# A change to a kernel

A Trainium2 kernel in Tile. Each change is traced through the code before it is run; then its result is given, and at the end why.

## The inputs

From the reference program:

~~~python
D_MODEL = 1024
BATCH = 1
SEQ = 512
DEPTH = 2
D_MIX = D_MODEL
MLA_HEADS = 8
QK_NOPE_DIM = 64
QK_ROPE_DIM = 32
V_HEAD_DIM = 64
Q_LORA_RANK = 256
KV_LORA_RANK = 128
MLA_WIDTH = MLA_HEADS * V_HEAD_DIM
ROPE_THETA = 10000.0
Q_BLOCK = 128
SSM_WIDTH = D_MIX - MLA_WIDTH
SSM_GROUP = 16
SSM_GROUPS = SSM_WIDTH // SSM_GROUP
SSM_STATE = 64
DT_MIN = 0.001
DT_MAX = 0.1
IN_WIDTH = Q_LORA_RANK + KV_LORA_RANK + QK_ROPE_DIM + SSM_WIDTH
MEM_LEN = 256
X_HEADS = 4
X_HEAD_DIM = D_MODEL // X_HEADS
D_FF = -(-8 * D_MODEL // (3 * 256)) * 256
EPS = 1e-6
kernel_name = 'hybrid_mla_s5_memory_decoder'
~~~

The reference program's inputs, by name, type and shape:

~~~text
x: float32 [1, 512, 1024]
mem: float32 [1, 256, 1024]
positions: int32 [1, 512]
norm_mix_g: float32 [2, 1024]
w_in: float32 [2, 1024, 928]
q_norm_g: float32 [2, 256]
w_uq: float32 [2, 256, 768]
kv_norm_g: float32 [2, 128]
w_ukv: float32 [2, 128, 1024]
ssm_lambda_re: float32 [2, 32, 64]
ssm_lambda_im: float32 [2, 32, 64]
ssm_log_dt: float32 [2, 32]
ssm_b_re: float32 [2, 32, 64, 16]
ssm_b_im: float32 [2, 32, 64, 16]
ssm_c_re: float32 [2, 32, 16, 64]
ssm_c_im: float32 [2, 32, 16, 64]
ssm_d: float32 [2, 512]
ssm_w_glu: float32 [2, 512, 512]
ssm_b_glu: float32 [2, 512]
attn_out_g: float32 [2, 512]
ssm_out_g: float32 [2, 512]
w_out: float32 [2, 1024, 1024]
norm_x_g: float32 [2, 1024]
mem_norm_g: float32 [2, 1024]
w_xq: float32 [2, 1024, 1024]
w_xkv: float32 [2, 1024, 2048]
w_xo: float32 [2, 1024, 1024]
norm_ffn_g: float32 [2, 1024]
w_gate: float32 [2, 1024, 2816]
w_up: float32 [2, 1024, 2816]
w_down: float32 [2, 2816, 1024]
final_norm_g: float32 [1024]
~~~

## The kernel

This version passes the check below. Parts that the changes do not touch are left out, as marked.

~~~python
import math
from contextlib import ExitStack
import numpy as np
import concourse.bass as bass
import concourse.tile as tile
from concourse import mybir
from concourse._compat import with_exitstack
F32 = mybir.dt.float32
F32R = mybir.dt.float32r
I32 = mybir.dt.int32
AF = mybir.ActivationFunctionType
ALU = mybir.AluOpType
PSUM = bass.MemoryType.PSUM
DRAM = bass.MemoryType.DRAM
DM, S, L, MEM = 1024, 512, 2, 256
H, NOPE, ROPE, VD = 8, 64, 32, 64
QR, KVR = 256, 128
G, GC, ST = 32, 16, 64
DFF = 2816
NFF = DFF // 128
XH, XD = 4, 256
EPS = 1e-6
THETA = 10000.0
T = 8
NJ = S // T
KT = DM // 128
COLS = {}
# ... lines 28 to 31 left out
    _c += _w
NCOL = _c
CID, CMASK, CE, CE16, CROPE = 0, 128, 256, 384, 400
NCONST = 416
MAGIC = 12582912.0
TWO_PI = 2.0 * math.pi
PI_A = 6.28125
PI_B = float(np.float32(np.floor((TWO_PI - PI_A) * 2.0 ** 21) / 2.0 ** 21))
PI_C = TWO_PI - PI_A - PI_B
PI_LIM = 3.1415925
FF_CHUNKS = ((0, 8), (8, 7), (15, 7))
# ... lines 43 to 46 left out
def lay_out(v):
# ... lines 48 to 51 left out
    out["pos"] = np.tile(v["positions"].reshape(1, S), (128, 1))
    const = np.zeros((128, NCONST), np.float32)
# ... lines 54 to 56 left out
    const[:64, CE:CE + 128] = (r[:64, None] % 32 == r[None, :] % 32)
    const[:, CE16:CE16 + 16] = (r[:, None] % 16 == r[None, :16])
    freqs = np.float32(THETA) ** (-np.arange(0, ROPE, 2, dtype=np.float32) / np.float32(ROPE))
    for base, c in ((0, CROPE), (64, CROPE + 4)):
        for i in range(64):
            p = base + i
            const[p, c] = freqs[i % 16]
            const[p, c + 1] = -1.0 if i < 32 else 0.0
            const[p, c + 2] = 0.0 if i < 32 else (-1.0 if i % 32 < 16 else 1.0)
            const[p, c + 3] = math.pi / 2 if i < 32 else 0.0
    out["const"] = const
    def col(a):
        return a.reshape(L, -1, 128).transpose(0, 2, 1)
# ... lines 70 to 73 left out
    def state(a):
        return a.reshape(L, G // 2, 2 * ST).transpose(0, 2, 1)
    ldt = np.broadcast_to(v["ssm_log_dt"][:, :, None], (L, G, ST))
    def mat(a):
        return a.reshape(L, G // 2, 2 * ST, GC).transpose(0, 2, 1, 3).reshape(L, 128, (G // 2) * GC)
# ... lines 79 to 115 left out
class Trunk:
    def __init__(self, ctx, tc, A, out, depth=L, dbg=None):
        self.tc, self.nc, self.A, self.out, self.dbg = tc, tc.nc, A, out, dbg or {}
        self.sb = ctx.enter_context(tc.tile_pool(name="sb", bufs=1))
        self.ps = ctx.enter_context(tc.tile_pool(name="ps", bufs=1, space=PSUM))
        self.dr = ctx.enter_context(tc.tile_pool(name="dr", bufs=1, space=DRAM))
        self.depth = depth
        self.n = 0
    BUFS = {"raw": 2, "whi": 2, "wlo": 2, "hi": 20, "lo": 20, "tmp": 6, "R": 4, "s5b": 6, "s5w": 3, "P": 2,
            "mm": 4, "s": 2, "t": 2, "sm": 8, "stat": 4, "sc": 3}
    def t(self, shape, tag, dtype=F32, name=None):
        self.n += 1
        return self.sb.tile(list(shape), dtype, tag=tag, name=name or f"{tag}{self.n}", bufs=self.BUFS.get(tag, 1))
    def p(self, tag):
        self.n += 1
        return self.ps.tile([128, 512], F32, tag=tag, name=f"{tag}{self.n}", bufs=self.BUFS[tag])
    def dram(self, shape, name):
        return self.dr.tile(list(shape), F32, tag=name, name=name)
    def load_w(self, ap):
        nc, width = self.nc, ap.shape[-1]
        raw = self.t([128, 1024], "raw")
        hi = self.t([128, 1024], "whi", F32R)
        lo = self.t([128, 1024], "wlo", F32R)
        raw, hi, lo = raw[:, :width], hi[:, :width], lo[:, :width]
# ... lines 140 to 143 left out
    def mm3(self, ps, pairs):
        n = len(pairs)
        for i, ((wh, wl), (xh, xl)) in enumerate(pairs):
            self.nc.tensor.matmul(ps, wh, xh, start=i == 0, stop=False)
            self.nc.tensor.matmul(ps, wh, xl, start=False, stop=False)
            last = self.nc.tensor.matmul(ps, wl, xh, start=False, stop=i == n - 1)
        return last
    def after(self, ins, dep):
        if dep is not None:
            self.tc.add_manual_dep(ins.ins, dep.ins.name,
# ... lines 154 to 156 left out
    def slot(self):
        return self.t([128, 512], "hi", F32R), self.t([128, 512], "lo", F32R)
    def split(self, src, scale=None, out=None, lo_eng=None, dep=None):
        nc = self.nc
        eng = lo_eng or nc.vector
        hi, lo = out or self.slot()
        if scale is None:
            a = nc.scalar.activation(hi, src, AF.Copy)
            b = eng.tensor_tensor(lo, src, hi.bitcast(F32), ALU.subtract)
        else:
            a = nc.scalar.activation(hi, src, AF.Copy, scale=scale)
            b = eng.scalar_tensor_tensor(lo, src, scale, hi.bitcast(F32), ALU.mult, ALU.subtract)
        self.after(a, dep)
        self.after(b, dep)
        return hi, lo
    def load_w_slots(self, ap):
        raw = self.t([128, 1024], "raw")
        width = ap.shape[-1]
        self.nc.sync.dma_start(raw[:, :width], ap)
        return [self.split(raw[:, c:c + 512]) for c in range(0, width, 512)]
    def stats(self, tiles, dim, bcast=True, add_eng=None):
        nc = self.nc
        n = tiles[0].shape[-1]
        nb = n // 128
        acc = self.t([128, 512], "tmp")[:, :n]
        for i, x in enumerate(tiles):
            if i == 0:
                nc.scalar.activation(acc, x, AF.Square)
            else:
                sq = self.t([128, 512], "tmp")[:, :n]
                nc.scalar.activation(sq, x, AF.Square)
                (add_eng or nc.gpsimd).tensor_tensor(acc, acc, sq, ALU.add)
        ps = self.p("t")
        for b in range(nb):
            nc.tensor.matmul(ps[:, b:b + 1], acc[:, b * 128:(b + 1) * 128], self.ones[:, 0:1], start=True, stop=True)
        ms = self.t([128, 4], "stat")[:, :nb]
        nc.vector.tensor_scalar(ms, ps[:, :nb], 1.0 / dim, EPS, ALU.mult, ALU.add)
        col = self.t([128, 4], "stat")[:, :nb]
        nc.gpsimd.tensor_tensor(col, ms, self.mhalf[:, :nb], ALU.pow)
        if not bcast:
            return col, None
        dg = self.t([128, 4, 128], "tmp")[:, :nb]
        nc.vector.tensor_tensor(dg, self.ident.unsqueeze(1).to_broadcast([128, nb, 128]),
                                col.unsqueeze(2).to_broadcast([128, nb, 128]), ALU.mult)
        ps2 = self.p("t")[:, :n]
        nc.tensor.matmul(ps2, self.ones, dg.rearrange("p a b -> p (a b)"), start=True, stop=True)
        R = self.t([128, 512], "R")[:, :n]
        nc.scalar.activation(R, ps2, AF.Copy)
        return col, R
    def setup(self):
        nc, A = self.nc, self.A
# ... lines 208 to 225 left out
        nc.scalar.activation(self.maskr, c[:, CMASK:CMASK + 128], AF.Copy)
    def rope_tables(self):
        nc, c = self.nc, self.c
        pos = self.t([128, 512], "tmp", I32)
        nc.sync.dma_start(pos, self.A["pos"])
        posf = self.t([128, 512], "tmp")
        nc.vector.tensor_copy(posf, pos)
        self.base = []
        for par, c0, r0 in ((0, CROPE + 4, 64), (1, CROPE, 0)):
            b = self.t([128, 512], f"base{par}")
            rr = slice(r0, r0 + 64)
            nc.vector.memset(b[64 - r0:128 - r0], 1.0)
            ang = self.t([128, 512], "tmp")
            nc.vector.tensor_scalar(ang[rr], posf[rr], c[rr, c0:c0 + 1], None, ALU.mult)
            red = self.reduce(ang[rr], self.t([128, 512], "tmp")[rr], self.t([128, 512], "tmp")[rr])
            ab = self.t([128, 512], "tmp")[rr]
            nc.vector.scalar_tensor_tensor(ab, red, -1.0, red, ALU.mult, ALU.max)
            nc.vector.tensor_scalar(ab, ab, c[rr, c0 + 1:c0 + 2], c[rr, c0 + 3:c0 + 4], ALU.mult, ALU.add)
            nc.vector.scalar_tensor_tensor(ab, red, c[rr, c0 + 2:c0 + 3], ab, ALU.mult, ALU.add)
            nc.scalar.activation(b[rr], ab, AF.Sin)
            self.base.append(b)
    def load_h(self, src, split=False):
        self.hs = []
        for b in range(2):
            ht = self.t([128, 4, S], "s5b")
            if split:
                for k in range(4):
                    self.nc.sync.dma_start(ht[:, k], src[4 * b + k])
            else:
                self.nc.sync.dma_start(ht, src[4 * b:4 * b + 4].rearrange("k p t -> p k t"))
            self.hs += [ht[:, k] for k in range(4)]
    def reduce(self, ang, k, r):
        nc = self.nc
        nc.vector.tensor_scalar(k, ang, 1.0 / TWO_PI, MAGIC, ALU.mult, ALU.add)
        nc.vector.tensor_scalar(k, k, MAGIC, None, ALU.subtract)
        nc.vector.scalar_tensor_tensor(r, k, -PI_A, ang, ALU.mult, ALU.add)
        nc.vector.scalar_tensor_tensor(r, k, -PI_B, r, ALU.mult, ALU.add)
        nc.vector.scalar_tensor_tensor(r, k, -PI_C, r, ALU.mult, ALU.add)
        nc.vector.tensor_scalar(r, r, PI_LIM, -PI_LIM, ALU.min, ALU.max)
        return r
    def mem_stats(self):
        nc = self.nc
        acc = self.t([128, 512], "tmp")[:, :MEM]
        for k in range(KT):
            if k % 2 == 0:
                mem = self.t([128, 2, MEM], "tmp")
                nc.sync.dma_start(mem, self.A["memT"][k:k + 2].rearrange("k p m -> p k m"))
            if k == 0:
                nc.scalar.activation(acc, mem[:, 0, :], AF.Square)
            else:
                sq = self.t([128, 512], "tmp")[:, :MEM]
                nc.scalar.activation(sq, mem[:, k % 2, :], AF.Square)
                nc.gpsimd.tensor_tensor(acc, acc, sq, ALU.add)
        ps = self.p("t")
        for b in range(2):
            nc.tensor.matmul(ps[:, b:b + 1], acc[:, b * 128:(b + 1) * 128], self.ones[:, 0:1], start=True, stop=True)
        ms = self.t([128, 4], "stat")[:, :2]
        nc.vector.tensor_scalar(ms, ps[:, :2], 1.0 / DM, EPS, ALU.mult, ALU.add)
        self.mcol = self.t([128, 2], "mcol")
        nc.gpsimd.tensor_tensor(self.mcol, ms, self.mhalf[:, :2], ALU.pow)
        dg = self.t([128, 4, 128], "tmp")[:, :2]
        nc.vector.tensor_tensor(dg, self.ident.unsqueeze(1).to_broadcast([128, 2, 128]),
                                self.mcol.unsqueeze(2).to_broadcast([128, 2, 128]), ALU.mult)
        ps2 = self.p("t")[:, :MEM]
        nc.tensor.matmul(ps2, self.ones, dg.rearrange("p a b -> p (a b)"), start=True, stop=True)
        self.mR = self.t([128, MEM], "mR")
        nc.scalar.activation(self.mR, ps2, AF.Copy)
    def s5_params(self, l):
        nc, V, P = self.nc, self.nc.vector, self.nc.gpsimd
        slot = self.t([128, 2048], "s5b")
# ... lines 296 to 305 left out
        Bre, Bim, Cre, Cim = (pk[:, 48 + i * 256:48 + (i + 1) * 256].rearrange("p (q c) -> p q c", c=16)
                              for i in range(4))
# ... lines 308 to 312 left out
        k, r, ab, sn, cs = sl(), sl(), sl(), sl(), sl()
# ... lines 314 to 319 left out
        Q = slot2[:, :960].rearrange("p (q w) -> p q w", q=4)
        pw = slot2[:, 960:1536].rearrange("p (x t q) -> p x t q", x=4, t=9)
        Pre, Pim, Are, Aim = pw[:, 0], pw[:, 1], pw[:, 2], pw[:, 3]
        t1, t2 = sl(4), sl(4)
# ... lines 324 to 360 left out
        Bbr, Bbi = bb[:, 0], bb[:, 1]
        def f(x):
            return x.unsqueeze(2).to_broadcast([128, 16, 16])
        w = self.t([128, 16, 16], "tmp")
        V.tensor_tensor(Bbr, f(fr), Bre, ALU.mult)
        V.tensor_tensor(w, f(fi), Bim, ALU.mult)
        V.tensor_tensor(Bbr, Bbr, w, ALU.subtract)
        w = self.t([128, 16, 16], "tmp")
        V.tensor_tensor(Bbi, f(fr), Bim, ALU.mult)
        V.tensor_tensor(w, f(fi), Bre, ALU.mult)
        V.tensor_tensor(Bbi, Bbi, w, ALU.add)
        nCim = Cim
        V.tensor_scalar(nCim, Cim, -1.0, None, ALU.mult)
        bd = self.t([128, 2, 16, 2, 16], "s5b")
# ... lines 375 to 377 left out
            P.tensor_copy(bd[rr, :, :, g2, :], bb[rr])
        dBT, dCA, dQ = self.dram([2, 4, 128, 512], f"dBT{l}"), self.dram([2, 4, 128, 512], f"dCA{l}"), \
            self.dram([512, 240], f"dQ{l}")
        psK = self.p("t")
        n = 0
        for q in range(4):
            qs = slice(4 * q, 4 * q + 4)
            def pb(x, lo, m):
                return x[:, lo:lo + m, qs].rearrange("p t q -> p q t").unsqueeze(3).to_broadcast([128, 4, m, 16])
            def cb(x, m):
                return x[:, qs, :].unsqueeze(2).to_broadcast([128, 4, m, 16])
            for ri in range(2):
                E = V if ri == 0 else P
                bt = self.t([128, 4, 8, 16], "tmp")
                tt = self.t([128, 4, 8, 16], "tmp")
                x, y, op = (Bbr, Bbi, ALU.subtract) if ri == 0 else (Bbi, Bbr, ALU.add)
                self.bmul(E, bt, Pre, 0, 8, x, qs)
                self.bmul(E, tt, Pim, 0, 8, y, qs)
                E.tensor_tensor(bt, bt, tt, op)
                pt = self.p("t")
                for i in range(4):
                    nc.tensor.transpose(pt[:, i * 128:(i + 1) * 128], bt[:, i].rearrange("p a b -> p (a b)"),
                                        self.ident)
                bs = self.t([128, 512], "s5w")
                nc.scalar.activation(bs, pt, AF.Copy)
                nc.sync.dma_start(dBT[ri, q], bs)
            cas = []
            for ri in range(2):
                E = V if ri == 0 else P
                ca = self.t([128, 4, 9, 16], "tmp")
                tt = self.t([128, 4, 9, 16], "tmp")
                x, y, op = (Cre, nCim, ALU.add) if ri == 0 else (nCim, Cre, ALU.subtract)
                self.bmul(E, ca, Pre, 0, 9, x, qs)
                self.bmul(E, tt, Pim, 0, 9, y, qs)
                E.tensor_tensor(ca, ca, tt, op)
                nc.sync.dma_start(dCA[ri, q].rearrange("p (q c) -> p q c", q=4),
                                  ca.rearrange("p q t c -> p q (t c)")[:, :, 16:144])
                cas.append(ca)
            for i in range(4):
                for ri in range(2):
                    nc.tensor.matmul(psK[32 * i:32 * i + 32, q * 128:(q + 1) * 128],
                                     bd[:, ri, 4 * q + i].rearrange("p a b -> p (a b)"),
                                     cas[ri][:, i, 0:8].rearrange("p t c -> p (t c)"),
                                     start=ri == 0, stop=ri == 1)
        P.memset(Q[:, :, 0:112], 0.0)
        nc.scalar.activation(Q[:, :, 112:240], psK.rearrange("p (q c) -> p q c", q=4), AF.Copy)
        e16 = self.c[:, CE16:CE16 + 16]
# ... lines 425 to 427 left out
        sa = self.t([128, 2, 9, 16], "s5A")
        V.tensor_copy(sa, pw[:, 2:4])
        self.s5 = (dBT, dCA, dQ, sa)
    def bmul(self, E, out, pw, lo, m, x, qs):
        E.tensor_tensor(out, pw[:, lo:lo + m, qs].rearrange("p t q -> p q t").unsqueeze(3).to_broadcast([128, 4, m, 16]),
                        x[:, qs, :].unsqueeze(2).to_broadcast([128, 4, m, 16]), ALU.mult)
    def g(self, l, name, k):
        o, w = COLS[name]
        return self.gn[:, l, o + k:o + k + 1]
    def normed(self, l, name):
        hs = self.hs
        _, R = self.stats(hs, DM)
        return [self.split(hs[k], self.g(l, name, k)) for k in range(KT)], R
    def mm_block(self, ap, X, ps, m=128):
        hi, lo = self.load_w(ap)
        self.mm3(ps, [((hi[:, k * m:(k + 1) * m], lo[:, k * m:(k + 1) * m]), X[k]) for k in range(len(X))])
    def in_proj(self, l):
        nc, A = self.nc, self.A
        X, R = self.normed(l, "mix")
# ... lines 447 to 460 left out
    def in_proj2(self, l, X, R):
        nc, A = self.nc, self.A
        ps = self.p("mm")
        self.mm_block(A["w_ckv"][l, 0], X, ps)
        ckv = self.t([128, 512], "tmp")
        nc.vector.tensor_tensor(ckv, ps, R, ALU.mult)
        self.kvcol, self.kvR = self.stats([ckv], KVR)
        self.ckv = self.split(ckv, self.g(l, "kv", 0))
        ps = self.p("mm")[:64]
        self.mm_block(A["w_kr"][l, 0], X, ps, 64)
        kr = self.t([128, 512], "tmp")[:64]
        nc.vector.tensor_tensor(kr, ps, R[:64], ALU.mult)
        nc.vector.tensor_tensor(kr, kr, self.base[1][:64], ALU.mult)
        ps = self.p("t")
        nc.tensor.matmul(ps, self.c[:64, CE:CE + 128], kr, start=True, stop=True)
        self.krot = self.t([128, 512], "tmp")
        nc.scalar.activation(self.krot, ps, AF.Copy)
        cqs = []
        self.cq = []
        for m in range(2):
            ps = self.p("mm")
            self.mm_block(A["w_cq"][l, m], X, ps)
            cq = self.t([128, 512], "tmp")
            nc.vector.tensor_tensor(cq, ps, R, ALU.mult)
            cqs.append(cq)
            self.cq.append(self.split(cq, self.g(l, "q", m)))
        _, Rq = self.stats(cqs, QR, add_eng=nc.vector)
        self.Rq = []
        for par in range(2):
            r = self.t([128, 512], "R")
            nc.vector.scalar_tensor_tensor(r, Rq, (NOPE + ROPE) ** -0.5, self.base[par], ALU.mult, ALU.mult)
            self.Rq.append(r)
    def mla_prep(self, l):
        nc, A = self.nc, self.A
        krh, krl = self.split(self.krot)
        wk, wv = self.load_w_slots(A["w_ukv"][l])
        vs = []
        for tb in range(4):
            ps = self.p("mm")
            ts = slice(tb * 128, (tb + 1) * 128)
            self.mm3(ps, [((self.ckv[0][:, ts], self.ckv[1][:, ts]), wv)])
            vs.append(self.split(ps, self.kvcol[:, tb:tb + 1]))
        a_all = self.t([128, 4, 512], "s5b")
        a_out = [a_all[:, k] for k in range(4)]
        self.mla_state = (krh, krl, wk, vs, a_out)
        self.done = []
        return a_out
    def mla_pair(self, l, pairs):
        nc, A = self.nc, self.A
        krh, krl, wk, vs, a_out = self.mla_state
        for pair in pairs:
            (wq,) = self.load_w_slots(A["w_uq"][l, pair])
            ps = self.p("mm")
            cs = slice(pair * 128, (pair + 1) * 128)
            self.mm3(ps, [((wk[0][:, cs], wk[1][:, cs]), self.ckv)])
            kf = self.t([128, 512], "tmp")
            nc.vector.tensor_tensor(kf, ps, self.kvR, ALU.mult)
            outs = []
            for par in range(2):
                hd = pair * 2 + par
                dep = self.done[hd - 2] if hd >= 2 else None
                nr = slice(64 * par, 64 * par + 64)
                rr = slice(64 - 64 * par, 128 - 64 * par)
                kh, kl = self.slot()
# ... lines 525 to 544 left out
                for I in range(2):
# ... lines 546 to 554 left out
                    for b in range(I + 1):
# ... lines 556 to 563 left out
                        T_ = self.slot()
# ... lines 565 to 570 left out
                            nc.tensor.matmul(o, vh, ph, start=kb == 0, stop=False)
                            nc.tensor.matmul(o, vh, pl, start=False, stop=False)
                            last = nc.tensor.matmul(o, vl, ph, start=False, stop=kb == i1)
                self.done.append(last)
                outs.append(po)
            a = a_out[pair]
            nc.scalar.activation(a[0:64], outs[0][0:64], AF.Copy)
            nc.vector.tensor_copy(a[64:128], outs[1][64:128])
    def softmax(self, ps):
        nc = self.nc
        n = ps.shape[-1]
        st = self.t([128, 4], "sm")
        nc.vector.tensor_reduce(st[:, 0:1], ps, mybir.AxisListType.X, ALU.max, negate=True)
        p = self.t([128, 512], "P")[:, :n]
        nc.scalar.activation(p, ps, AF.Exp, bias=st[:, 0:1], accum_out=st[:, 1:2])
        nc.vector.reciprocal(st[:, 2:3], st[:, 1:2])
        nc.vector.tensor_scalar(p, p, st[:, 2:3], None, ALU.mult)
        return p
    def s5_scan(self, l):
        nc, V, P = self.nc, self.nc.vector, self.nc.gpsimd
        dBT, dCA, dQ, sa = self.s5
        X = self.t([128, 2, 16, 8, 8], "s5b")
        Xf = X.rearrange("p r q a b -> p r q (a b)")
        for hf in range(2):
            for ri in range(2):
                ps = self.p("s")
                for qq in range(2):
                    q = hf * 2 + qq
                    w = self.t([128, 512], "s5w")
                    nc.sync.dma_start(w, dBT[ri, q])
                    for i in range(4):
                        for g2 in range(2):
                            nc.tensor.matmul(ps[g2 * 64:g2 * 64 + 64, (qq * 4 + i) * 64:(qq * 4 + i + 1) * 64],
                                             w[:, i * 128 + g2 * 64:i * 128 + g2 * 64 + 64],
                                             self.U2[:, (q * 4 + i) * 2 + g2, :], start=True, stop=True)
                nc.scalar.activation(Xf[:, ri, hf * 8:hf * 8 + 8], ps.rearrange("p (q j) -> p q j", j=64), AF.Copy)
        Are, Aim = sa[:, 0], sa[:, 1]
        nAim = self.t([128, 9, 16], "nAim")
        V.tensor_scalar(nAim, Aim, -1.0, None, ALU.mult)
        def step(dst, src, k, nj):
            t1 = self.t([128, 2, 16, 8], "sc")[:, :, :, :nj]
            t2 = self.t([128, 2, 16, 8], "sc")[:, :, :, :nj]
            def c(x):
                return x[:, k].unsqueeze(2).to_broadcast([128, 16, nj])
            for ri in range(2):
                V.tensor_tensor(t1[:, ri], src[:, ri], c(Are), ALU.mult)
            V.tensor_tensor(t2[:, 0], src[:, 1], c(nAim), ALU.mult)
            V.tensor_tensor(t2[:, 1], src[:, 0], c(Aim), ALU.mult)
            V.tensor_tensor(t1, t1, t2, ALU.add)
            V.tensor_tensor(dst, dst, t1, ALU.add)
        for i in range(1, 8):
            step(X[:, :, :, :, i], X[:, :, :, :, i - 1], 1, 8)
        Sj = self.t([128, 2, 16, 8], "Sj")
        V.memset(Sj[:, :, :, 0:1], 0.0)
        V.tensor_copy(Sj[:, :, :, 1:8], X[:, :, :, 0:7, 7])
        for J in range(1, 7):
            step(Sj[:, :, :, J + 1:J + 2], Sj[:, :, :, J:J + 1], 8, 1)
        W = self.t([128, 2, 16, 8, 8], "s5b")
        def ab(x, ps):
            return x[:, 0:8, ps].rearrange("p i q -> p q i").unsqueeze(2).to_broadcast([128, 8, 8, 8])
        def sb(x):
            return x.unsqueeze(3).to_broadcast([128, 8, 8, 8])
        for hf in range(2):
            hs = slice(hf * 8, hf * 8 + 8)
            for ri, (c2, E) in enumerate(((nAim, V), (Aim, P))):
                t2 = self.t([128, 8, 8, 8], "tmp")
                E.tensor_tensor(W[:, ri, hs], ab(Are, hs), sb(Sj[:, ri, hs]), ALU.mult)
                E.tensor_tensor(t2, ab(c2, hs), sb(Sj[:, 1 - ri, hs]), ALU.mult)
                E.tensor_tensor(W[:, ri, hs], W[:, ri, hs], t2, ALU.add)
                E.tensor_tensor(W[:, ri, hs, :, 1:8], W[:, ri, hs, :, 1:8], X[:, ri, hs, :, 0:7], ALU.add)
        self.W = W.rearrange("p r q a b -> p r q (a b)")
    def s5_m0(self, l):
        nc = self.nc
        dQ = self.s5[2]
        qv = dQ.rearrange("(g c) w -> c g w", c=16)
        self.m0 = []
        for hf in range(2):
            m0 = self.t([128, 16, 128], "s5b")
            for b in range(8):
                nc.sync.dma_start(m0[b * 16:(b + 1) * 16], qv[:, hf * 16:hf * 16 + 16, b * 16:b * 16 + 128])
            self.m0.append(m0)
    def s5_y(self, l):
        nc = self.nc
        dBT, dCA, dQ, sa = self.s5
        y = self.t([128, 32, 64], "s5b")
        dy = [self.dram([128, 16, 64], f"dy{l}_{i}") for i in range(2)]
        yv = y.rearrange("p (q g) j -> p q g j", g=2)
        for half in range(2):
            pss = [self.p("s") for _ in range(2)]
            for qq in range(2):
                q = half * 2 + qq
                ca = []
                for ri in range(2):
                    w = self.t([128, 512], "s5w")
                    nc.sync.dma_start(w, dCA[ri, q])
                    ca.append(w)
                if True:
                    for i in range(4):
                        o = [ps[:, (qq * 4 + i) * 64:(qq * 4 + i + 1) * 64] for ps in pss]
                        for ri in range(2):
                            for g2 in range(2):
                                rr = slice(g2 * 64, g2 * 64 + 64)
                                nc.tensor.matmul(o[g2], ca[ri][rr, i * 128:(i + 1) * 128],
                                                 self.W[rr, ri, q * 4 + i, :], start=ri == 0, stop=False)
                        for g2 in range(2):
                            gi = i * 2 + g2
                            nc.tensor.matmul(o[g2], self.m0[half][:, qq * 8 + gi, :], self.U2[:, q * 8 + gi, :],
                                             start=False, stop=True)
            for g2 in range(2):
                nc.scalar.activation(yv[:, half * 8:half * 8 + 8, g2, :],
                                     pss[g2].rearrange("p (q j) -> p q j", j=64), AF.Copy)
            gs = slice(half * 16, half * 16 + 16)
            nc.sync.dma_start(dy[half], y[:, gs])
            if half == 0:
                yS = self.t([128, 4, 8, 64], "s5b")
            for g8 in range(8):
                nc.sync.dma_start(yS[g8 * 16:(g8 + 1) * 16, half * 2:half * 2 + 2],
                                  dy[half].rearrange("(s c) (t g) j -> g c t s j", c=16, g=8)[g8])
        Gs = []
        for k in range(4):
            gl = self.t([128, 512], "tmp")
            nc.scalar.activation(gl, yS[:, k].rearrange("p s j -> p (s j)"), AF.Gelu_apprx_tanh)
            Gs.append(self.split(gl))
        self.yS, self.Gs = yS, Gs
    def s5_glu(self, l):
        nc, yS, Gs = self.nc, self.yS, self.Gs
        so_all = self.t([128, 4, 512], "s5b")
        s_out = [so_all[:, k] for k in range(4)]
        for half in range(2):
            wh, wl = self.load_w(self.A["w_glu"][l, half])
            for mm in range(2):
                m = half * 2 + mm
                ps = self.p("mm")
                self.mm3(ps, [((wh[:, mm * 512 + k * 128:mm * 512 + (k + 1) * 128],
                                wl[:, mm * 512 + k * 128:mm * 512 + (k + 1) * 128]), Gs[k]) for k in range(4)])
                sg = self.t([128, 512], "tmp")
                nc.scalar.activation(sg, ps, AF.Sigmoid, bias=self.g(l, "bglu", m))
                so = s_out[m]
                nc.vector.tensor_tensor(so.rearrange("p (j s) -> p s j", s=8), yS[:, m],
                                        sg.rearrange("p (s j) -> p s j", s=8), ALU.mult)
        return s_out
    def memg(self, l):
        nc = self.nc
        X = []
        for k in range(0, KT, 2):
            mem = self.t([128, 2, MEM], "tmp")
            nc.sync.dma_start(mem, self.A["memT"][k:k + 2].rearrange("k p m -> p k m"))
            hi, lo = self.slot()
            for j in range(2):
                cs = slice(j * 256, (j + 1) * 256)
                self.split(mem[:, j], self.g(l, "mem", k + j), out=(hi[:, cs], lo[:, cs]))
                X.append((hi[:, cs], lo[:, cs]))
        return X
    def xk_part(self, l):
        X = self.memg(l)
        self.xk = self.t([128, KT, MEM], "xk")
        for m in range(KT):
            ps = self.p("mm")[:, :MEM]
            self.mm_block(self.A["w_xk"][l, m], X, ps)
            self.nc.vector.tensor_tensor(self.xk[:, m], ps, self.mR, ALU.mult)
# ... lines 731 to 745 left out
    def residual(self, ps, m, spill=None):
        self.nc.vector.tensor_tensor(self.hs[m], ps, self.hs[m], ALU.add)
        if spill is not None:
            self.nc.sync.dma_start(spill[m], self.hs[m])
    def mix_out(self, l, a_out, s_out):
        nc = self.nc
        X = []
        self.load_h(self.A["xT"] if l == 0 else self.dh)
        for tiles, name in ((s_out, "ssm"), (a_out, "attn")):
            _, R = self.stats(tiles, 512)
# ... lines 756 to 764 left out
    def cross(self, l):
        nc, A = self.nc, self.A
        X, R = self.normed(l, "x")
# ... lines 768 to 772 left out
            nc.vector.scalar_tensor_tensor(qf, ps, XD ** -0.5, R, ALU.mult, ALU.mult)
            qs_.append(self.split(qf))
        O = []
        done = []
        mg = self.memg(l)
        for hd in range(XH):
            dep = done[hd - 2] if hd >= 2 else None
            K = self.split(self.xk[:, 2 * hd:2 * hd + 2, :].rearrange("p k m -> p (k m)"), lo_eng=nc.gpsimd, dep=dep)
            pts = []
            for i2 in range(2):
                ps = self.p("s")
# ... lines 784 to 811 left out
            for dt in range(2):
                ps = self.p("mm")
                c0 = (hd % 2) * 256 + dt * 128
                for i2 in range(2):
                    ms = [slice(mb * 256, (mb + 1) * 256) for mb in range(2)]
                    last = self.mm3(ps[:, ms[i2]], [
                        ((vsp[mb][0][:, c0:c0 + 128], vsp[mb][1][:, c0:c0 + 128]),
                         (pts[i2][0][:, ms[mb]], pts[i2][1][:, ms[mb]])) for mb in range(2)])
                of = self.t([128, 512], "tmp")
                nc.vector.tensor_copy(of, ps)
                O.append(self.split(of))
            done.append(last)
        for m in range(KT):
            ps = self.p("mm")
            self.mm_block(A["w_xo"][l, m], O, ps)
            self.residual(ps, m)
    def ffn(self, l):
        nc, A = self.nc, self.A
        if l + 1 < self.depth:
            self.dh = self.dram([KT, 128, S], f"dh{l}")
        X, R = self.normed(l, "ffn")
        for ci, (k0, nk) in enumerate(FF_CHUNKS):
            Ys = []
            for m in range(k0, k0 + nk):
                pg = self.p("mm")
                self.mm_block(A["w_gate"][l, m], X, pg)
                gf = self.t([128, 512], "tmp")
                nc.vector.tensor_tensor(gf, pg, R, ALU.mult)
                nc.scalar.activation(gf, gf, AF.Silu)
                pu = self.p("mm")
                self.mm_block(A["w_up"][l, m], X, pu)
                uf = self.t([128, 512], "tmp")
                nc.vector.tensor_tensor(uf, pu, R, ALU.mult)
                nc.gpsimd.tensor_tensor(uf, uf, gf, ALU.mult)
                Ys.append(self.split(uf))
            for m in range(KT):
                ps = self.p("mm")
                self.mm_block(A[f"w_down{ci}"][l, m], Ys, ps)
                self.residual(ps, m, self.dh if ci == len(FF_CHUNKS) - 1 and l + 1 < self.depth else None)
    def final(self):
        nc = self.nc
        hs = self.hs
        _, R = self.stats(hs, DM)
        for k in range(KT):
            nc.vector.scalar_tensor_tensor(hs[k], hs[k], self.fin[:, k:k + 1], R, ALU.mult, ALU.mult)
            nc.sync.dma_start(self.out[k], hs[k])
    def run(self):
        self.setup()
        for l in range(self.depth):
            X, R = self.in_proj(l)
            if l == 0:
                self.rope_tables()
                self.s5_params(0)
            self.s5_m0(l)
            self.in_proj2(l, X, R)
            a_out = self.mla_prep(l)
            self.s5_scan(l)
            self.s5_y(l)
            self.mla_pair(l, (0, 1))
            s_out = self.s5_glu(l)
            self.mla_pair(l, (2, 3))
            if l == 0:
                self.mem_stats()
            self.xk_part(l)
            self.mix_out(l, a_out, s_out)
            self.cross(l)
            if l + 1 < self.depth:
                self.s5_params(l + 1)
            self.ffn(l)
        self.final()
@with_exitstack
def trunk(ctx: ExitStack, tc: tile.TileContext, A: dict, out: bass.AP, depth: int = L):
    Trunk(ctx, tc, A, out, depth).run()
def kernel(**inputs):
# ... lines 886 to 889 left out
    A = {n: nc.dram_tensor(n, a.shape, mybir.dt.from_np(a.dtype), kind="ExternalInput").ap() for n, a in arrays.items()}
    out = nc.dram_tensor("outT", (KT, 128, S), F32, kind="ExternalOutput").ap()
# ... lines 892 to 896 left out
~~~

## The check

Each version is built for the chip and then run in the instruction-level simulator with its race detector on. The run must end, and the outputs must be finite and agree with the reference within bounds. A version can fail by a data race, a semaphore race, a deadlock, NaN or inf, wrong values, a read of memory that it has not written, or a refusal by the build. The simulator fills memory that was never written with NaN and refuses most reads of bytes that still belong to an earlier tile. Tile gives a tile its slot at its first write; tiles of one tag take their slots in the order in which the code first writes them, while other ready work may be reordered; a deadlock over slots is found when the kernel is built. The race detector takes semaphore waits and drains, with what follows from them, as order. Queue order serves between TensorE's matmuls and transposes, except in the row-tile case below; on another engine it does not order a compute instruction's write after an earlier compute instruction's read, whatever the distance. It also counts as data races, when nothing orders them, two engines on one PSUM bank and 32-partition quadrant, reads included; two matmuls from different row tiles of one tiling mode into one bank and quadrant; and two Pool instructions in which different Q7 cores both read or both write the same 16 partitions, the cores being counted from each operand's start partition. A wait on an engine's compute instruction covers its earlier compute instructions. Most reads of SBUF or PSUM bytes last written under another tensor's name are refused, padding included.

## Change 1, to the kernel above

~~~diff
--- before.py
+++ after.py
@@ -32,7 +32,7 @@
     _c += _w
 NCOL = _c
 CID, CMASK, CE, CE16, CROPE = 0, 128, 256, 384, 400
-NCONST = 416
+NCONST = 404
 MAGIC = 12582912.0
 TWO_PI = 2.0 * math.pi
 PI_A = 6.28125
@@ -57,13 +57,11 @@
     const[:64, CE:CE + 128] = (r[:64, None] % 32 == r[None, :] % 32)
     const[:, CE16:CE16 + 16] = (r[:, None] % 16 == r[None, :16])
     freqs = np.float32(THETA) ** (-np.arange(0, ROPE, 2, dtype=np.float32) / np.float32(ROPE))
-    for base, c in ((0, CROPE), (64, CROPE + 4)):
-        for i in range(64):
-            p = base + i
-            const[p, c] = freqs[i % 16]
-            const[p, c + 1] = -1.0 if i < 32 else 0.0
-            const[p, c + 2] = 0.0 if i < 32 else (-1.0 if i % 32 < 16 else 1.0)
-            const[p, c + 3] = math.pi / 2 if i < 32 else 0.0
+    for p in range(128):
+        i = p % 64
+        const[p, CROPE:CROPE + 4] = (freqs[i % 16], -1.0 if i < 32 else 0.0,
+                                     0.0 if i < 32 else (-1.0 if i % 32 < 16 else 1.0),
+                                     math.pi / 2 if i < 32 else 0.0)
     out["const"] = const
     def col(a):
         return a.reshape(L, -1, 128).transpose(0, 2, 1)
@@ -121,7 +119,7 @@
         self.dr = ctx.enter_context(tc.tile_pool(name="dr", bufs=1, space=DRAM))
         self.depth = depth
         self.n = 0
-    BUFS = {"raw": 2, "whi": 2, "wlo": 2, "hi": 20, "lo": 20, "tmp": 6, "R": 4, "s5b": 6, "s5w": 3, "P": 2,
+    BUFS = {"raw": 2, "whi": 2, "wlo": 2, "hi": 20, "lo": 20, "tmp": 5, "tmps": 2, "R": 4, "s5b": 6, "s5w": 3, "P": 2,
             "mm": 4, "s": 2, "t": 2, "sm": 8, "stat": 4, "sc": 3}
     def t(self, shape, tag, dtype=F32, name=None):
         self.n += 1
@@ -174,16 +172,16 @@
         width = ap.shape[-1]
         self.nc.sync.dma_start(raw[:, :width], ap)
         return [self.split(raw[:, c:c + 512]) for c in range(0, width, 512)]
-    def stats(self, tiles, dim, bcast=True, add_eng=None):
+    def stats(self, tiles, dim, add_eng=None, tag="tmp"):
         nc = self.nc
         n = tiles[0].shape[-1]
         nb = n // 128
-        acc = self.t([128, 512], "tmp")[:, :n]
+        acc = self.t([128, 512], tag)[:, :n]
         for i, x in enumerate(tiles):
             if i == 0:
                 nc.scalar.activation(acc, x, AF.Square)
             else:
-                sq = self.t([128, 512], "tmp")[:, :n]
+                sq = self.t([128, 512], tag)[:, :n]
                 nc.scalar.activation(sq, x, AF.Square)
                 (add_eng or nc.gpsimd).tensor_tensor(acc, acc, sq, ALU.add)
         ps = self.p("t")
@@ -193,9 +191,7 @@
         nc.vector.tensor_scalar(ms, ps[:, :nb], 1.0 / dim, EPS, ALU.mult, ALU.add)
         col = self.t([128, 4], "stat")[:, :nb]
         nc.gpsimd.tensor_tensor(col, ms, self.mhalf[:, :nb], ALU.pow)
-        if not bcast:
-            return col, None
-        dg = self.t([128, 4, 128], "tmp")[:, :nb]
+        dg = self.t([128, 4, 128], tag)[:, :nb]
         nc.vector.tensor_tensor(dg, self.ident.unsqueeze(1).to_broadcast([128, nb, 128]),
                                 col.unsqueeze(2).to_broadcast([128, nb, 128]), ALU.mult)
         ps2 = self.p("t")[:, :n]
@@ -226,23 +222,21 @@
         nc.scalar.activation(self.maskr, c[:, CMASK:CMASK + 128], AF.Copy)
     def rope_tables(self):
         nc, c = self.nc, self.c
-        pos = self.t([128, 512], "tmp", I32)
+        pos = self.t([128, 512], "tmps", I32)
         nc.sync.dma_start(pos, self.A["pos"])
-        posf = self.t([128, 512], "tmp")
+        w = self.t([128, 4, 512], "s5b")
+        posf, ang, k, r = (w[:, i] for i in range(4))
         nc.vector.tensor_copy(posf, pos)
+        nc.vector.tensor_scalar(ang, posf, c[:, CROPE:CROPE + 1], None, ALU.mult)
+        self.reduce(ang, k, r)
+        nc.vector.scalar_tensor_tensor(ang, r, -1.0, r, ALU.mult, ALU.max)
+        nc.vector.tensor_scalar(ang, ang, c[:, CROPE + 1:CROPE + 2], c[:, CROPE + 3:CROPE + 4], ALU.mult, ALU.add)
+        nc.vector.scalar_tensor_tensor(ang, r, c[:, CROPE + 2:CROPE + 3], ang, ALU.mult, ALU.add)
         self.base = []
-        for par, c0, r0 in ((0, CROPE + 4, 64), (1, CROPE, 0)):
-            b = self.t([128, 512], f"base{par}")
-            rr = slice(r0, r0 + 64)
+        for r0 in (64, 0):
+            b = self.t([128, 512], f"base{r0}")
             nc.vector.memset(b[64 - r0:128 - r0], 1.0)
-            ang = self.t([128, 512], "tmp")
-            nc.vector.tensor_scalar(ang[rr], posf[rr], c[rr, c0:c0 + 1], None, ALU.mult)
-            red = self.reduce(ang[rr], self.t([128, 512], "tmp")[rr], self.t([128, 512], "tmp")[rr])
-            ab = self.t([128, 512], "tmp")[rr]
-            nc.vector.scalar_tensor_tensor(ab, red, -1.0, red, ALU.mult, ALU.max)
-            nc.vector.tensor_scalar(ab, ab, c[rr, c0 + 1:c0 + 2], c[rr, c0 + 3:c0 + 4], ALU.mult, ALU.add)
-            nc.vector.scalar_tensor_tensor(ab, red, c[rr, c0 + 2:c0 + 3], ab, ALU.mult, ALU.add)
-            nc.scalar.activation(b[rr], ab, AF.Sin)
+            nc.scalar.activation(b[r0:r0 + 64], ang[r0:r0 + 64], AF.Sin)
             self.base.append(b)
     def load_h(self, src, split=False):
         self.hs = []
@@ -265,16 +259,16 @@
         return r
     def mem_stats(self):
         nc = self.nc
-        acc = self.t([128, 512], "tmp")[:, :MEM]
+        acc = self.t([128, 512], "tmps")[:, :MEM]
         for k in range(KT):
             if k % 2 == 0:
-                mem = self.t([128, 2, MEM], "tmp")
+                mem = self.t([128, 2, MEM], "tmps")
                 nc.sync.dma_start(mem, self.A["memT"][k:k + 2].rearrange("k p m -> p k m"))
             if k == 0:
                 nc.scalar.activation(acc, mem[:, 0, :], AF.Square)
             else:
-                sq = self.t([128, 512], "tmp")[:, :MEM]
-                nc.scalar.activation(sq, mem[:, k % 2, :], AF.Square)
+                sq = mem[:, k % 2, :]
+                nc.scalar.activation(sq, sq, AF.Square)
                 nc.gpsimd.tensor_tensor(acc, acc, sq, ALU.add)
         ps = self.p("t")
         for b in range(2):
@@ -283,7 +277,7 @@
         nc.vector.tensor_scalar(ms, ps[:, :2], 1.0 / DM, EPS, ALU.mult, ALU.add)
         self.mcol = self.t([128, 2], "mcol")
         nc.gpsimd.tensor_tensor(self.mcol, ms, self.mhalf[:, :2], ALU.pow)
-        dg = self.t([128, 4, 128], "tmp")[:, :2]
+        dg = self.t([128, 4, 128], "tmps")[:, :2]
         nc.vector.tensor_tensor(dg, self.ident.unsqueeze(1).to_broadcast([128, 2, 128]),
                                 self.mcol.unsqueeze(2).to_broadcast([128, 2, 128]), ALU.mult)
         ps2 = self.p("t")[:, :MEM]
@@ -361,11 +355,11 @@
         Bbr, Bbi = bb[:, 0], bb[:, 1]
         def f(x):
             return x.unsqueeze(2).to_broadcast([128, 16, 16])
-        w = self.t([128, 16, 16], "tmp")
+        w = self.t([128, 16, 16], "tmps")
         V.tensor_tensor(Bbr, f(fr), Bre, ALU.mult)
         V.tensor_tensor(w, f(fi), Bim, ALU.mult)
         V.tensor_tensor(Bbr, Bbr, w, ALU.subtract)
-        w = self.t([128, 16, 16], "tmp")
+        w = self.t([128, 16, 16], "tmps")
         V.tensor_tensor(Bbi, f(fr), Bim, ALU.mult)
         V.tensor_tensor(w, f(fi), Bre, ALU.mult)
         V.tensor_tensor(Bbi, Bbi, w, ALU.add)
@@ -378,47 +372,45 @@
             P.tensor_copy(bd[rr, :, :, g2, :], bb[rr])
         dBT, dCA, dQ = self.dram([2, 4, 128, 512], f"dBT{l}"), self.dram([2, 4, 128, 512], f"dCA{l}"), \
             self.dram([512, 240], f"dQ{l}")
-        psK = self.p("t")
-        n = 0
         for q in range(4):
             qs = slice(4 * q, 4 * q + 4)
-            def pb(x, lo, m):
-                return x[:, lo:lo + m, qs].rearrange("p t q -> p q t").unsqueeze(3).to_broadcast([128, 4, m, 16])
-            def cb(x, m):
-                return x[:, qs, :].unsqueeze(2).to_broadcast([128, 4, m, 16])
             for ri in range(2):
                 E = V if ri == 0 else P
-                bt = self.t([128, 4, 8, 16], "tmp")
-                tt = self.t([128, 4, 8, 16], "tmp")
+                bt = self.t([128, 4, 8, 16], "s5w")
+                tt = self.t([128, 4, 8, 16], "tmps")
                 x, y, op = (Bbr, Bbi, ALU.subtract) if ri == 0 else (Bbi, Bbr, ALU.add)
                 self.bmul(E, bt, Pre, 0, 8, x, qs)
                 self.bmul(E, tt, Pim, 0, 8, y, qs)
                 E.tensor_tensor(bt, bt, tt, op)
-                pt = self.p("t")
+                pt = self.p("s")
                 for i in range(4):
                     nc.tensor.transpose(pt[:, i * 128:(i + 1) * 128], bt[:, i].rearrange("p a b -> p (a b)"),
                                         self.ident)
                 bs = self.t([128, 512], "s5w")
                 nc.scalar.activation(bs, pt, AF.Copy)
                 nc.sync.dma_start(dBT[ri, q], bs)
+        psK = self.p("s")
+        for q in range(4):
+            qs = slice(4 * q, 4 * q + 4)
             cas = []
             for ri in range(2):
                 E = V if ri == 0 else P
-                ca = self.t([128, 4, 9, 16], "tmp")
-                tt = self.t([128, 4, 9, 16], "tmp")
+                ca = self.t([128, 4, 8, 16], "s5w")
+                tt = self.t([128, 4, 8, 16], "tmps")
                 x, y, op = (Cre, nCim, ALU.add) if ri == 0 else (nCim, Cre, ALU.subtract)
-                self.bmul(E, ca, Pre, 0, 9, x, qs)
-                self.bmul(E, tt, Pim, 0, 9, y, qs)
+                self.bmul(E, ca, Pre, 1, 8, x, qs)
+                self.bmul(E, tt, Pim, 1, 8, y, qs)
                 E.tensor_tensor(ca, ca, tt, op)
-                nc.sync.dma_start(dCA[ri, q].rearrange("p (q c) -> p q c", q=4),
-                                  ca.rearrange("p q t c -> p q (t c)")[:, :, 16:144])
+                nc.sync.dma_start(dCA[ri, q], ca.rearrange("p q t c -> p (q t c)"))
                 cas.append(ca)
             for i in range(4):
-                for ri in range(2):
-                    nc.tensor.matmul(psK[32 * i:32 * i + 32, q * 128:(q + 1) * 128],
-                                     bd[:, ri, 4 * q + i].rearrange("p a b -> p (a b)"),
-                                     cas[ri][:, i, 0:8].rearrange("p t c -> p (t c)"),
-                                     start=ri == 0, stop=ri == 1)
+                o = psK[32 * i:32 * i + 32, q * 128:(q + 1) * 128]
+                for t0, t1 in ((0, 1), (1, 8)):
+                    for ri in range(2):
+                        rhs = (Cre, nCim)[ri][:, 4 * q + i] if t0 == 0 else \
+                            cas[ri][:, i, 0:7].rearrange("p t c -> p (t c)")
+                        nc.tensor.matmul(o[:, t0 * 16:t1 * 16], bd[:, ri, 4 * q + i].rearrange("p a b -> p (a b)"),
+                                         rhs, start=ri == 0, stop=ri == 1)
         P.memset(Q[:, :, 0:112], 0.0)
         nc.scalar.activation(Q[:, :, 112:240], psK.rearrange("p (q c) -> p q c", q=4), AF.Copy)
         e16 = self.c[:, CE16:CE16 + 16]
@@ -503,22 +495,22 @@
         a_all = self.t([128, 4, 512], "s5b")
         a_out = [a_all[:, k] for k in range(4)]
         self.mla_state = (krh, krl, wk, vs, a_out)
-        self.done = []
         return a_out
-    def mla_pair(self, l, pairs):
+    def mla_head(self, l, hd):
         nc, A = self.nc, self.A
         krh, krl, wk, vs, a_out = self.mla_state
-        for pair in pairs:
-            (wq,) = self.load_w_slots(A["w_uq"][l, pair])
+        pair, par = hd // 2, hd % 2
+        if par == 0:
+            (self.wq,) = self.load_w_slots(A["w_uq"][l, pair])
             ps = self.p("mm")
             cs = slice(pair * 128, (pair + 1) * 128)
             self.mm3(ps, [((wk[0][:, cs], wk[1][:, cs]), self.ckv)])
-            kf = self.t([128, 512], "tmp")
-            nc.vector.tensor_tensor(kf, ps, self.kvR, ALU.mult)
-            outs = []
-            for par in range(2):
-                hd = pair * 2 + par
-                dep = self.done[hd - 2] if hd >= 2 else None
+            self.kf = self.t([128, 512], "tmp")
+            nc.vector.tensor_tensor(self.kf, ps, self.kvR, ALU.mult)
+        wq, kf = self.wq, self.kf
+        if True:
+            if True:
+                dep = None
                 nr = slice(64 * par, 64 * par + 64)
                 rr = slice(64 - 64 * par, 128 - 64 * par)
                 kh, kl = self.slot()
@@ -571,11 +563,11 @@
                             nc.tensor.matmul(o, vh, ph, start=kb == 0, stop=False)
                             nc.tensor.matmul(o, vh, pl, start=False, stop=False)
                             last = nc.tensor.matmul(o, vl, ph, start=False, stop=kb == i1)
-                self.done.append(last)
-                outs.append(po)
-            a = a_out[pair]
-            nc.scalar.activation(a[0:64], outs[0][0:64], AF.Copy)
-            nc.vector.tensor_copy(a[64:128], outs[1][64:128])
+                a = a_out[pair]
+                if par == 0:
+                    nc.scalar.activation(a[0:64], po[0:64], AF.Copy)
+                else:
+                    nc.vector.tensor_copy(a[64:128], po[64:128])
     def softmax(self, ps):
         nc = self.nc
         n = ps.shape[-1]
@@ -586,9 +578,9 @@
         nc.vector.reciprocal(st[:, 2:3], st[:, 1:2])
         nc.vector.tensor_scalar(p, p, st[:, 2:3], None, ALU.mult)
         return p
-    def s5_scan(self, l):
-        nc, V, P = self.nc, self.nc.vector, self.nc.gpsimd
-        dBT, dCA, dQ, sa = self.s5
+    def s5_v(self, l):
+        nc = self.nc
+        dBT = self.s5[0]
         X = self.t([128, 2, 16, 8, 8], "s5b")
         Xf = X.rearrange("p r q a b -> p r q (a b)")
         for hf in range(2):
@@ -604,6 +596,10 @@
                                              w[:, i * 128 + g2 * 64:i * 128 + g2 * 64 + 64],
                                              self.U2[:, (q * 4 + i) * 2 + g2, :], start=True, stop=True)
                 nc.scalar.activation(Xf[:, ri, hf * 8:hf * 8 + 8], ps.rearrange("p (q j) -> p q j", j=64), AF.Copy)
+        self.X = X
+    def s5_scan(self, l):
+        nc, V, P = self.nc, self.nc.vector, self.nc.gpsimd
+        sa, X = self.s5[3], self.X
         Are, Aim = sa[:, 0], sa[:, 1]
         nAim = self.t([128, 9, 16], "nAim")
         V.tensor_scalar(nAim, Aim, -1.0, None, ALU.mult)
@@ -633,7 +629,7 @@
         for hf in range(2):
             hs = slice(hf * 8, hf * 8 + 8)
             for ri, (c2, E) in enumerate(((nAim, V), (Aim, P))):
-                t2 = self.t([128, 8, 8, 8], "tmp")
+                t2 = self.t([128, 8, 8, 8], "tmps")
                 E.tensor_tensor(W[:, ri, hs], ab(Are, hs), sb(Sj[:, ri, hs]), ALU.mult)
                 E.tensor_tensor(t2, ab(c2, hs), sb(Sj[:, 1 - ri, hs]), ALU.mult)
                 E.tensor_tensor(W[:, ri, hs], W[:, ri, hs], t2, ALU.add)
@@ -686,12 +682,15 @@
             for g8 in range(8):
                 nc.sync.dma_start(yS[g8 * 16:(g8 + 1) * 16, half * 2:half * 2 + 2],
                                   dy[half].rearrange("(s c) (t g) j -> g c t s j", c=16, g=8)[g8])
+        self.yS = yS
+    def s5_gelu(self, l):
+        nc, yS = self.nc, self.yS
         Gs = []
         for k in range(4):
-            gl = self.t([128, 512], "tmp")
+            gl = self.t([128, 512], "tmps")
             nc.scalar.activation(gl, yS[:, k].rearrange("p s j -> p (s j)"), AF.Gelu_apprx_tanh)
             Gs.append(self.split(gl))
-        self.yS, self.Gs = yS, Gs
+        self.Gs = Gs
     def s5_glu(self, l):
         nc, yS, Gs = self.nc, self.yS, self.Gs
         so_all = self.t([128, 4, 512], "s5b")
@@ -703,7 +702,7 @@
                 ps = self.p("mm")
                 self.mm3(ps, [((wh[:, mm * 512 + k * 128:mm * 512 + (k + 1) * 128],
                                 wl[:, mm * 512 + k * 128:mm * 512 + (k + 1) * 128]), Gs[k]) for k in range(4)])
-                sg = self.t([128, 512], "tmp")
+                sg = self.t([128, 512], "tmps")
                 nc.scalar.activation(sg, ps, AF.Sigmoid, bias=self.g(l, "bglu", m))
                 so = s_out[m]
                 nc.vector.tensor_tensor(so.rearrange("p (j s) -> p s j", s=8), yS[:, m],
@@ -713,7 +712,7 @@
         nc = self.nc
         X = []
         for k in range(0, KT, 2):
-            mem = self.t([128, 2, MEM], "tmp")
+            mem = self.t([128, 2, MEM], "tmps")
             nc.sync.dma_start(mem, self.A["memT"][k:k + 2].rearrange("k p m -> p k m"))
             hi, lo = self.slot()
             for j in range(2):
@@ -721,10 +720,10 @@
                 self.split(mem[:, j], self.g(l, "mem", k + j), out=(hi[:, cs], lo[:, cs]))
                 X.append((hi[:, cs], lo[:, cs]))
         return X
-    def xk_part(self, l):
-        X = self.memg(l)
-        self.xk = self.t([128, KT, MEM], "xk")
-        for m in range(KT):
+    def xk_part(self, l, X, ms):
+        if ms[0] == 0:
+            self.xk = self.t([128, KT, MEM], "xk")
+        for m in ms:
             ps = self.p("mm")[:, :MEM]
             self.mm_block(self.A["w_xk"][l, m], X, ps)
             self.nc.vector.tensor_tensor(self.xk[:, m], ps, self.mR, ALU.mult)
@@ -773,11 +772,9 @@
             nc.vector.scalar_tensor_tensor(qf, ps, XD ** -0.5, R, ALU.mult, ALU.mult)
             qs_.append(self.split(qf))
         O = []
-        done = []
         mg = self.memg(l)
         for hd in range(XH):
-            dep = done[hd - 2] if hd >= 2 else None
-            K = self.split(self.xk[:, 2 * hd:2 * hd + 2, :].rearrange("p k m -> p (k m)"), lo_eng=nc.gpsimd, dep=dep)
+            K = self.split(self.xk[:, 2 * hd:2 * hd + 2, :].rearrange("p k m -> p (k m)"), lo_eng=nc.gpsimd)
             pts = []
             for i2 in range(2):
                 ps = self.p("s")
@@ -814,18 +811,17 @@
                 c0 = (hd % 2) * 256 + dt * 128
                 for i2 in range(2):
                     ms = [slice(mb * 256, (mb + 1) * 256) for mb in range(2)]
-                    last = self.mm3(ps[:, ms[i2]], [
+                    self.mm3(ps[:, ms[i2]], [
                         ((vsp[mb][0][:, c0:c0 + 128], vsp[mb][1][:, c0:c0 + 128]),
                          (pts[i2][0][:, ms[mb]], pts[i2][1][:, ms[mb]])) for mb in range(2)])
                 of = self.t([128, 512], "tmp")
                 nc.vector.tensor_copy(of, ps)
                 O.append(self.split(of))
-            done.append(last)
         for m in range(KT):
             ps = self.p("mm")
             self.mm_block(A["w_xo"][l, m], O, ps)
             self.residual(ps, m)
-    def ffn(self, l):
+    def ffn(self, l, hook):
         nc, A = self.nc, self.A
         if l + 1 < self.depth:
             self.dh = self.dram([KT, 128, S], f"dh{l}")
@@ -844,6 +840,8 @@
                 nc.vector.tensor_tensor(uf, pu, R, ALU.mult)
                 nc.gpsimd.tensor_tensor(uf, uf, gf, ALU.mult)
                 Ys.append(self.split(uf))
+            if ci == 0:
+                hook()
             for m in range(KT):
                 ps = self.p("mm")
                 self.mm_block(A[f"w_down{ci}"][l, m], Ys, ps)
@@ -861,23 +859,27 @@
             X, R = self.in_proj(l)
             if l == 0:
                 self.rope_tables()
+            self.in_proj2(l, X, R)
+            mg = self.memg(l)
+            if l == 0:
                 self.s5_params(0)
+                self.mem_stats()
             self.s5_m0(l)
-            self.in_proj2(l, X, R)
+            self.s5_v(l)
             a_out = self.mla_prep(l)
             self.s5_scan(l)
-            self.s5_y(l)
-            self.mla_pair(l, (0, 1))
-            s_out = self.s5_glu(l)
-            self.mla_pair(l, (2, 3))
-            if l == 0:
-                self.mem_stats()
-            self.xk_part(l)
+            for hd in range(H):
+                self.mla_head(l, hd)
+                self.xk_part(l, mg, [hd])
+                if hd == 1:
+                    self.s5_y(l)
+                if hd == 3:
+                    self.s5_gelu(l)
+                if hd == 5:
+                    s_out = self.s5_glu(l)
             self.mix_out(l, a_out, s_out)
             self.cross(l)
-            if l + 1 < self.depth:
-                self.s5_params(l + 1)
-            self.ffn(l)
+            self.ffn(l, lambda: self.s5_params(l + 1) if l + 1 < self.depth else None)
         self.final()
 @with_exitstack
 def trunk(ctx: ExitStack, tc: tile.TileContext, A: dict, out: bass.AP, depth: int = L):
~~~

### Trace

1. The diff, hunk by hunk.
- `NCONST` 416→404; one four-column rope group at `CROPE` now covers all 128 rows.
- `BUFS`: tmp 6→5, new `tmps` 2. `stats` gains `tag` and loses `bcast`.
- `rope_tables`: work goes into one `s5b` tile; `base64` and `base0` replace `base0/1`.
- `mem_stats`: `tmps`, squares in place. `s5_params`: scratch in `tmps` and `s5w`, transposes and `psK` in PSUM tag `s`, powers 1..8, power 0 from C itself.
- `mla_pair` becomes `mla_head`; `done` goes and `dep = None`. `s5_scan` splits into `s5_v` and scan; `s5_gelu` leaves `s5_y`.
- `memg` and `xk_part` separate; `cross` drops its dep; `ffn` takes a hook; `run` is reordered.

2. Rope. Is each row fed the right constants? Before, rows 64..127 used `CROPE+4` and rows 0..63 used `CROPE`, both with i = p mod 64. The new loop gives the same values. `for r0 in (64, 0)`: the first tile has ones at 0..63 and Sin at 64..127, the second the reverse. `self.base[1][:64]` therefore reads Sin rows, as before. All 128 rows of `pos` are filled by `np.tile`. The largest column read is 403, inside 404.

3. `mem_stats` with two `tmps` slots. acc holds one and mem the other; the next mem waits for the add of the second half. `activation(sq, sq, Square)` is an exact in-place write on one half. dg is first written after the matmuls have read acc and after the last mem is dead. `memg`'s four mem tiles come earlier in tag order and need only their own splits. Nothing sticks here.

4. `s5_params`, power offset. `bmul(E, ca, Pre, 1, 8, ...)` makes powers 1..8, and the full 512 columns go to `dCA`; formerly `[:, :, 16:144]` gave those same powers. The K matmul takes columns t=1..7 from `cas[ri][:, i, 0:7]` (powers 1..7). Power 0 gives `Cre` and `nCim`, since P⁰ is 1+0i and the ops are Cre·Pre+nCim·Pim and nCim·Pre−Cre·Pim. The entries of power 0 are set in left-out lines, but the name and the old use agree.

5. `psK` flags. For i=0, q=0 the order is start/stop on columns 0..15, then start/stop on 16..127. Does the second start damage the first group? The Trainium skill's PSUM page says `first_mm` clears bits and not data, over the bank and quadrants written; the first group is already closed. The values stay.

6. `s5w` (3 slots) and PSUM `s` (2). Loop one: bt, bs, bt, bs; bt dies at the transposes and bs at its DMA. Loop two: ca0 and ca1 live, the next ca takes the third. `psK` holds one `s` slot and no other `s` tile comes until the copy into Q. No cycle.

7. `s5b`, 6 slots, from `s5_m0`: U2, m0a, m0b, X, a_all, W make 6. X dies with the scan and m0a after half 0, then y and yS make U2, m0b, a_all, W, y, yS = 6. `so_all` comes after `s5_y` ends; m0, W and y are free by then. In the hook, hs holds 2 besides the s5_params tiles, as it did before `ffn`. This tag holds.

8. Space. tmp was 6 × 2304 B = 13824 B, since ca was 576 floats. It is now 5 × 2048 + 2 × 2048 = 14336 B. Growth is 512 B less the const columns; the total cannot be formed from the printed lines.

9. `hi`/`lo`, 20 slots each, with the new lifetimes. `memg` used to be made after `mla_pair(l, (2, 3))`; now `mg = self.memg(l)` precedes the heads and its last reader is `xk_part(l, mg, [7])`. Held at the start of head 4:
- ckv: 1, read again at hd 6 by `self.mm3(..., self.ckv)`.
- cq: 2, needed by later heads.
- mg: 4, from `for k in range(0, KT, 2)`.
- krh: 1; wk: 1, read at hd 6 by `wk[0][:, cs]`. wv is dead after vs.
- vs: 4, one per tb.
That is 13. `s5_gelu` runs after hd 3 and adds `Gs.append(self.split(gl))` four times, giving 17. Those are read only in `s5_glu`, called after hd 5.

10. Head 4 on top of 17. `load_w_slots(A["w_uq"][l, pair])` returns one pair: 18. `kh, kl = self.slot()`: 19. The scaled query hi/lo is made in left-out lines (525–544); the three-term product needs a split query of 128×512, so one more slot is the natural reading: 20. Then `T_ = self.slot()` inside `for b in range(I + 1)`: 21. At I=0 the query and key are still owed to I=1. Is the previous wq a spare? It is released after hd 3 and is not among the 17.

11. Before the change the same point had 9 + Gs 4 + wq, key, query, T_ = 17, and heads 4..7 ran after `s5_glu` with Gs dead. Head 0 now needs 13 + 4 = 17, and heads 2 and 3 the same, so the first trouble is head 4.

12. Can a later instruction free one of the 20 while T_ waits? mg is released only after m=7 and cq after hd 7. Gs needs the matmuls of `s5_glu`, whose outputs are `self.p("mm")`. Head 4's `po` is the accumulator that T_ feeds; its allocation is left out, but `s` and `t` have two buffers each for scores and transposes, so `mm` is its likely tag. Tiles of one tag are first written in code order, so the glu `mm` tiles come after `po`, which comes after T_. If `po` is `mm`, the chain Gs release → glu matmul → `mm` order → po → T_ keeps Gs from freeing a slot while T_ waits. The later `kh` of head 5 is behind T_ in `hi` as well.

13. Elsewhere. During `in_proj2` and `memg`, X 8 + ckv 1 + cq 2 + mg 4 = 15. In `cross`, qs_ 8 + mg 4 + K 1 with pts and vsp stays near the old count. In `ffn`, X 8 + Ys 8 = 16, and the hook's printed lines take no `hi`. Removing `done` only drops an added ordering; slot and data waits remain Tile's.

14. Layer 0 already meets step 12 at head 4, if the hidden query split takes a slot and `po` is `mm`. Numerics and memory reads traced clean. The expected result is a slot cycle over `hi`/`lo`, found when the kernel is built. The remaining doubt is in the unprinted query and `po` lines.

Verdict before the run: it deadlocks (chance of passing: 22 in 100).

### Result

The version passed the check.

## Why change 1 passed

A near version deadlocked:

~~~text
DeadlockException: Deadlock detected!
Tile Sj1495_7512 (needed by I-7513, InstMemset from kernel.py::620) is waiting for a slot of tag 'Sj' of pool 'sb' (bufs=1); all of that tag's slots are held by Sj243_1114.
Tile raw407_1878 (needed by I-1881, InstDMACopy from kernel.py::138) is waiting for a slot of tag 'raw' of pool 'sb' (bufs=2); all of that tag's slots are held by raw343_1619, raw376_1739.
Tile whi377_1740 (needed by I-1743, InstActivation from kernel.py::139) is waiting for a slot of tag 'whi' of pool 'sb' (bufs=2); all of that tag's slots are held by whi296_1308, whi327_1447.
[cut]
~~~

From that version to this one:

~~~diff
--- before.py
+++ after.py
@@ -268,6 +268,6 @@
                 nc.scalar.activation(acc, mem[:, 0, :], AF.Square)
             else:
-                sq = self.t([128, 512], "tmps")[:, :MEM]
-                nc.scalar.activation(sq, mem[:, k % 2, :], AF.Square)
+                sq = mem[:, k % 2, :]
+                nc.scalar.activation(sq, sq, AF.Square)
                 nc.gpsimd.tensor_tensor(acc, acc, sq, ALU.add)
         ps = self.p("t")
~~~

The tight place is `mem_stats` on tag `tmps`, cut to two slots. `acc` keeps one until the matmuls that read it; `mem` takes the other. At k=1 a third tile would be needed for the square. The passing version takes none: `sq = mem[:, k % 2, :]` and `nc.scalar.activation(sq, sq, AF.Square)` square in place. The half overwritten has no later reader but the add. `mem` is then released after the add at odd k, so the next load can take its slot. `dg` follows once `mem` or `acc` is dead.

The near version allocated `sq` from `tmps`. At k=1 its first write needs a slot, `acc` is held for the later matmuls, and `mem` cannot be released before that same activation has read it. This cycle exists on every schedule. The deciding rule, from the task's statement of Tile and from the message's wording, is that a tile waits until a slot of its tag is released.

The message is cut before any `tmps` line. Its printed waits are likely downstream: `Sj243_1114` stays held because the `t2` tiles of `s5_scan`, which come later in `tmps`, cannot be written; the `raw` and `whi` waits fit weight loads backed up behind the unfinished `mem_stats`. The lines that differ leave no other cause. Behaviour on a chip: not run.

The trace in hindsight. Steps 10 and 12 went wrong. Step 10 counted "so one more slot is the natural reading: 20", step 12 took `mm` as the "likely tag" of `po`, and neither asked whether the key and query could be released while T_ waits. Both lines are left out, and the forecast of a cycle rested on the pair of them. The printed part supports 17 slots held before head 4, then 18 with `wq` and 19 with `kh, kl`; `T_` makes 20, which equals `"hi": 20`. Nothing printed carries the count to 21. The pass shows that the assumed cycle did not arise.

Step 3 reached the right place and counted `acc` and `mem` correctly, and its "Nothing sticks here" is true of this version; it only left unsaid that a separate `sq` would be a third tile on two slots. Step 14 called the cycle the expected result although its own conditions were unseen. The counts in step 8 stand. In step 13 the 15 slots are an upper bound, since `memg` follows the last read of X in `in_proj2`.

To carry over. When a change moves scratch tiles to a tag with fewer slots, count at each first write the tiles of that tag that cannot be released while the new tile waits, including the source read by the very instruction that first writes the new tile. A count that exceeds the slots only by adding an unprinted tile is a doubt, not a finding.
